# Expert loop: earlier first activation transpose on the tensor engine, and a re-timed order of low-part weight splits on the vector engine

A Trainium2 kernel in raw Bass, reviewed for correctness before it was run.

## The reference

~~~python
import math
import jax, jax.numpy as jnp
from jax import lax
import numpy as np
D_MODEL = 1024
BATCH = 1
SEQ = 1024
DEPTH = 1
DEC_BATCH = 8
DEC_SEQ = 4
PAST_LEN = 8192
PAGE_SIZE = 128
D_A = D_MODEL // 2
H_A = 4
DK = D_A // H_A
DV = D_A // H_A
D_B = D_MODEL - D_A
POOL_WINDOWS = (2, 4, 8, 16)
POOL_GROUP = D_B // len(POOL_WINDOWS)
POOL_HIST = max(POOL_WINDOWS) - 1
D_MIX = D_A + D_B
D_IN = 4 * D_A + D_B
CHUNK = 64
N_EXPERTS = 32
TOP_K = 4
D_FF = 1024
SWIGLU_LIMIT = 7.0
SWIGLU_ALPHA = 1.702
EPS = 1e-6
kernel_name = "hymba_hgrn2_pool_moe_adaln_step"
def rmsnorm(x, w):
    xf = x.astype(jnp.float32)
    y = xf * lax.rsqrt(jnp.mean(xf * xf, axis=-1, keepdims=True) + EPS) * w.astype(jnp.float32)
    return y.astype(x.dtype)
def hgrn2_mix(q, f_pre, i, g, lb, head_norm, S0):
    f32 = jnp.float32
    Bn, T, _ = q.shape
    f = lb.astype(f32) + (1.0 - lb.astype(f32)) * jax.nn.sigmoid(f_pre.astype(f32))
    logf = jnp.log(f)
    k = 1.0 - f
    qa = jax.nn.silu(q.astype(f32))
    def heads(a):
        return a.reshape(Bn, T, H_A, -1).transpose(0, 2, 1, 3)
    qh, kh, gh, vh = heads(qa), heads(k), heads(logf), heads(i.astype(f32))
    C = min(CHUNK, T)
    n = -(-T // C)
    pad = n * C - T
    def chunks(a):
        a = jnp.pad(a, ((0, 0), (0, 0), (0, pad), (0, 0)))
        return a.reshape(Bn, H_A, n, C, a.shape[-1]).transpose(2, 0, 1, 3, 4)
    mask = jnp.tril(jnp.ones((C, C), dtype=bool))[:, :, None]
    def step(S, inp):
        qc, kc, vc, gc = inp
        b = jnp.cumsum(gc, axis=2)
        o_inter = jnp.einsum('bhtk,bhkv->bhtv', qc * jnp.exp(b), S)
        diff = b[:, :, :, None, :] - b[:, :, None, :, :]
        decay = jnp.exp(jnp.where(mask, diff, -jnp.inf))
        A = jnp.einsum('bhtk,bhsk,bhtsk->bhts', qc, kc, decay)
        o = o_inter + jnp.einsum('bhts,bhsv->bhtv', A, vc)
        b_last = b[:, :, -1:, :]
        S_new = jnp.exp(b_last[:, :, 0, :, None]) * S + jnp.einsum(
            'bhsk,bhsv->bhkv', kc * jnp.exp(b_last - b), vc)
        return S_new, o
    S, o = lax.scan(step, S0.astype(f32), (chunks(qh), chunks(kh), chunks(vh), chunks(gh)))
    o = o.transpose(1, 2, 0, 3, 4).reshape(Bn, H_A, n * C, DV)[:, :, :T]
    o = o * lax.rsqrt(jnp.mean(o * o, axis=-1, keepdims=True) + EPS) * head_norm.astype(f32)[None, :, None, :]
    o = o.transpose(0, 2, 1, 3).reshape(Bn, T, D_A) * jax.nn.silu(g.astype(f32))
    return o.astype(q.dtype), S
def pool_mix(v, hist, start, w_pool, pool_scale):
    f32 = jnp.float32
    T = v.shape[1]
    full = jnp.concatenate([hist.astype(v.dtype), v], axis=1)
    cs = jnp.pad(jnp.cumsum(full.astype(f32), axis=1), ((0, 0), (1, 0), (0, 0)))
    pos = start + jnp.arange(T) + 1
    outs = []
    for gi, w in enumerate(POOL_WINDOWS):
        ch = slice(gi * POOL_GROUP, (gi + 1) * POOL_GROUP)
        s = cs[:, POOL_HIST + 1:POOL_HIST + 1 + T, ch] - cs[:, POOL_HIST + 1 - w:POOL_HIST + 1 - w + T, ch]
        cnt = jnp.minimum(pos, w).astype(f32)[None, :, None]
        d = s / cnt - v[:, :, ch].astype(f32)
        outs.append(jnp.einsum('btc,cd->btd', d, w_pool[gi].astype(f32)))
    y = jnp.concatenate(outs, axis=-1) * pool_scale.astype(f32)
    return y.astype(v.dtype), full[:, -POOL_HIST:]
def moe(h, w_router, b_router, w_gu, b_gu, w_down, b_down):
    shp = h.shape
    hf = h.reshape(-1, shp[-1])
    n = hf.shape[0]
    logits = (hf @ w_router + b_router).astype(jnp.float32)
    top_val, top_idx = lax.top_k(logits, TOP_K)
    probs = jax.nn.softmax(top_val, axis=-1)
    flat_e = top_idx.reshape(-1)
    flat_tok = jnp.arange(n * TOP_K) // TOP_K
    order = jnp.argsort(flat_e)
    e_sorted = flat_e[order]
    tok_sorted = flat_tok[order]
    group_sizes = jnp.bincount(flat_e, length=N_EXPERTS).astype(jnp.int32)
    xs = hf[tok_sorted]
    gu = lax.ragged_dot(xs, w_gu, group_sizes) + b_gu[e_sorted]
    gate = jnp.minimum(gu[:, :D_FF], SWIGLU_LIMIT)
    up = jnp.clip(gu[:, D_FF:], -SWIGLU_LIMIT, SWIGLU_LIMIT)
    act = gate * jax.nn.sigmoid(SWIGLU_ALPHA * gate) * (up + 1.0)
    out = lax.ragged_dot(act.astype(w_down.dtype), w_down, group_sizes) + b_down[e_sorted]
    out = out * probs.reshape(-1)[order][:, None].astype(out.dtype)
    y = jax.ops.segment_sum(out, tok_sorted, num_segments=n)
    return y.reshape(shp).astype(h.dtype)
def layer(x, c, S0, hist, start, lb, w_ada, b_ada, norm1, norm2, w_in, hgrn_norm,
          w_pool, pool_scale, w_out, w_router, b_router, w_gu, b_gu, w_down, b_down):
    mod = (jax.nn.silu(c) @ w_ada + b_ada)[:, None, :]
    sh1, sc1, g1, sh2, sc2, g2 = jnp.split(mod, 6, axis=-1)
    h = rmsnorm(x, norm1) * (1 + sc1) + sh1
    u = h @ w_in
    q, f_pre, i, g, v = jnp.split(u, [D_A, 2 * D_A, 3 * D_A, 4 * D_A], axis=-1)
    o_a, S = hgrn2_mix(q, f_pre, i, g, lb, hgrn_norm, S0)
    o_b, new_hist = pool_mix(v, hist, start, w_pool, pool_scale)
    mix = jnp.concatenate([o_a, o_b], axis=-1) @ w_out
    x = x + g1 * mix
    h2 = rmsnorm(x, norm2) * (1 + sc2) + sh2
    x = x + g2 * moe(h2, w_router, b_router, w_gu, b_gu, w_down, b_down)
    return x, S, new_hist
def setup_inputs(seed: int = 0) -> dict:
    key = jax.random.key(seed)
    ks = jax.random.split(key, 24)
    f32 = jnp.float32
    nrm = lambda k, shp, s: jax.random.normal(k, shp, f32) * s
    return {
        "x_prompt": nrm(ks[0], (BATCH, SEQ, D_MODEL), 1.0),
        "x_sample": nrm(ks[1], (DEC_BATCH, DEC_SEQ, D_MODEL), 1.0),
        "state_hgrn": nrm(ks[2], (DEPTH, DEC_BATCH, H_A, DK, DV), 0.5),
        "state_pool": nrm(ks[3], (DEPTH, DEC_BATCH, POOL_HIST, D_B), 1.0),
        "c_prompt": nrm(ks[4], (BATCH, D_MODEL), 1.0),
        "c_sample": nrm(ks[5], (DEC_BATCH, D_MODEL), 1.0),
        "w_ada": nrm(ks[6], (DEPTH, D_MODEL, 6 * D_MODEL), 0.5 * D_MODEL ** -0.5),
        "b_ada": nrm(ks[7], (DEPTH, 6 * D_MODEL), 0.02),
        "norm1": 1.0 + nrm(ks[8], (DEPTH, D_MODEL), 0.02),
        "norm2": 1.0 + nrm(ks[9], (DEPTH, D_MODEL), 0.02),
        "w_in": nrm(ks[10], (DEPTH, D_MODEL, D_IN), D_MODEL ** -0.5),
        "lower_bounds": nrm(ks[11], (DEPTH + 1, D_A), 0.5),
        "hgrn_norm": 1.0 + nrm(ks[12], (DEPTH, H_A, DV), 0.02),
        "w_pool": nrm(ks[13], (DEPTH, len(POOL_WINDOWS), POOL_GROUP, POOL_GROUP), POOL_GROUP ** -0.5),
        "pool_scale": 1.0 + nrm(ks[14], (DEPTH, D_B), 0.1),
        "w_out": nrm(ks[15], (DEPTH, D_MIX, D_MODEL), D_MIX ** -0.5),
        "w_router": nrm(ks[16], (DEPTH, D_MODEL, N_EXPERTS), D_MODEL ** -0.5),
        "b_router": nrm(ks[17], (DEPTH, N_EXPERTS), 0.01),
        "w_gu": nrm(ks[18], (DEPTH, N_EXPERTS, D_MODEL, 2 * D_FF), D_MODEL ** -0.5),
        "b_gu": nrm(ks[19], (DEPTH, N_EXPERTS, 2 * D_FF), 0.02),
        "w_down": nrm(ks[20], (DEPTH, N_EXPERTS, D_FF, D_MODEL), D_FF ** -0.5),
        "b_down": nrm(ks[21], (DEPTH, N_EXPERTS, D_MODEL), 0.02),
        "final_norm": 1.0 + nrm(ks[22], (D_MODEL,), 0.02),
    }
def reference(x_prompt, x_sample, state_hgrn, state_pool, c_prompt, c_sample, w_ada, b_ada,
              norm1, norm2, w_in, lower_bounds, hgrn_norm, w_pool, pool_scale, w_out,
              w_router, b_router, w_gu, b_gu, w_down, b_down, final_norm):
    lbs = jnp.cumsum(jax.nn.softmax(lower_bounds.astype(jnp.float32), axis=0), axis=0)
    yp, ys = x_prompt, x_sample
    S0_prompt = jnp.zeros((x_prompt.shape[0], H_A, DK, DV), jnp.float32)
    hist_prompt = jnp.zeros((x_prompt.shape[0], POOL_HIST, D_B), x_prompt.dtype)
    Sp_l, Hp_l, Ss_l, Hs_l = [], [], [], []
    for l in range(DEPTH):
        params = (w_ada[l], b_ada[l], norm1[l], norm2[l], w_in[l], hgrn_norm[l], w_pool[l],
                  pool_scale[l], w_out[l], w_router[l], b_router[l], w_gu[l], b_gu[l],
                  w_down[l], b_down[l])
        yp, Sp, Hp = layer(yp, c_prompt, S0_prompt, hist_prompt, 0, lbs[l], *params)
        ys, Ss, Hs = layer(ys, c_sample, state_hgrn[l], state_pool[l], PAST_LEN, lbs[l], *params)
        Sp_l.append(Sp.astype(state_hgrn.dtype))
        Hp_l.append(Hp.astype(state_pool.dtype))
        Ss_l.append(Ss.astype(state_hgrn.dtype))
        Hs_l.append(Hs.astype(state_pool.dtype))
    y_prompt = rmsnorm(yp, final_norm)
    y_sample = rmsnorm(ys, final_norm)
    return (y_prompt, y_sample, jnp.stack(Sp_l), jnp.stack(Hp_l), jnp.stack(Ss_l), jnp.stack(Hs_l))
_drawn_inputs = setup_inputs
def setup_inputs(seed=0):
    import zlib
    import numpy as np
    out = dict(_drawn_inputs(seed))
    spreads = {}
    factors = {'norm1': 3.156,
     'norm2': 3.0,
     'hgrn_norm': 5.531,
     'b_router': 20.056,
     'b_gu': 8.0,
     'b_down': 42.403,
     'final_norm': 7.897}
    for name, (base, spread) in spreads.items():
        noise = np.random.default_rng([zlib.crc32(name.encode()), seed]).standard_normal(out[name].shape)
        drawn = base * np.exp(spread * noise) if base else spread * noise
        out[name] = __import__('jax').numpy.asarray(drawn.astype(out[name].dtype))
    for name, factor in factors.items():
        out[name] = (out[name] * factor).astype(out[name].dtype)
    return out
~~~

## The kernel before

This version passed the check below.

Parts that the change does not touch are left out, as marked.

~~~python
from contextlib import ExitStack
import concourse.bass as bass
from concourse import mybir
F32 = mybir.dt.float32
F32R = mybir.dt.float32r
BF16 = mybir.dt.bfloat16
I32 = mybir.dt.int32
U32 = mybir.dt.uint32
ALU = mybir.AluOpType
ACT = mybir.ActivationFunctionType
AX = mybir.AxisListType.X
P = 128
D = 1024
KT = D // P
H = 4
HW = H * P
D_IN = 4 * HW + HW
WINDOWS = (2, 4, 8, 16)
HIST = max(WINDOWS) - 1
NTOK = 1024
NB, TS = 8, 4
NS = NB * TS
TILES = NTOK // P
NT = NTOK + NS
NC = 1 + NB
MODS = 6
SH1, SC1, G1, SH2, SC2, G2 = range(MODS)
E = 32
TOPK = 4
FF = 1024
FT = FF // P
LIMIT = 7.0
ALPHA = 1.702
EPS = 1e-6
ITEM = P
TAILS = (32, 64)
TAIL = max(TAILS)
PARTS = 3
REGION = 12 * ITEM
SLOTS = E * REGION
GROUP, BLOCK = 6, 36
ITEMS = -(-(E + NT * TOPK // ITEM) // BLOCK) * BLOCK
ROWS = NT + P
IDLE = 1 + len(TAILS)
BLOCKS = (1, 2, 4, 8, 16, 32, 64)
BLOCKS_S = (1, 2)
CHUNKS = TILES // 2
USLOTS = 3
STEPS = 12
AHEAD_ADA = ((0, 7), (1, 3), (1, 7), (2, 3))
AHEAD_MOD = ((1, 1), (1, 5), (2, 1), (2, 5))
TILE_ADA = (0, 1, 4, 6)
TILE_MOD = (2, 3, 5, 6)
class Signals(dict):
# ... lines 55 to 57 left out
    def __missing__(self, name):
        self[name] = self.nc.alloc_semaphore(f"{self.phase}_{name}")
# ... lines 60 to 65 left out
def mixing(nc, a, scratch, out, keep):
    s = Signals(nc, "mix")
    with ExitStack() as ctx:
        def sb(name, shape, dt=F32):
            return ctx.enter_context(nc.sbuf_tensor(name, shape, dt))
# ... lines 71 to 95 left out
        RAMP = max(WINDOWS)
# ... lines 97 to 121 left out
        with ExitStack() as early:
            def at_first(name, shape, dt=F32):
                return early.enter_context(nc.sbuf_tensor(name, shape, dt))
# ... lines 125 to 127 left out
        with ExitStack() as ahead:
            def at_ahead(name, shape, dt=F32):
                return ahead.enter_context(nc.sbuf_tensor(name, shape, dt))
# ... lines 131 to 142 left out
        A = sb("A", [P, HW])
        S = sb("S", [P, HW])
# ... lines 145 to 157 left out
        PANELS = [2 * m + half for m in (SC1, SH1, G1, SC2, SH2, G2) for half in range(2)]
        EARLY, BEFORE = 4, 8
# ... lines 160 to 172 left out
        T0, T1, L0, L1, X0, X1, X2, X3 = (ctx.enter_context(nc.psum_tensor(n, [P, 512], F32))
# ... lines 174 to 199 left out
        NV = H * NB * (HIST + TS)
# ... lines 201 to 206 left out
        BLOCKS_FQ = 2 * H * CHUNKS
# ... lines 208 to 395 left out
        LV = len(BLOCKS) + 1
        PRE = 2
        @block.tensor
        def _(pe):
# ... lines 400 to 542 left out
            def project_out_sample(t):
                pe.wait_ge(s["oT"], t + 1)
                pe.wait_ge(s["pool_y"], t + 1)
                W = D // H
# ... lines 547 to 736 left out
        def _(act):
# ... lines 738 to 781 left out
            def gate_fq(n):
                N = width(n // (2 * H))
# ... lines 784 to 983 left out
        def _(dve):
# ... lines 985 to 1125 left out
            def residual_sample():
                W = D // H
# ... lines 1128 to 1356 left out
            M = ITEMS + 2
# ... lines 1358 to 1643 left out
def experts(nc, a, scratch, out, keep):
    s = Signals(nc, "moe")
    GU, GRAINS, RING = 2 * KT, 3 * KT, 8
    ORDER = [(kt, b) for kt in range(4) for b in range(2)] + [(kt, b) for b in range(2) for kt in range(4, KT)]
    TAILED = {6: (0, 1, 2), 11: (3, 4, 5, 6, 7)}
    FREED = [max(ORDER.index((kt, 1)), *(q for q, kts in TAILED.items() if kt in kts)) + 1 for kt in range(KT)]
    DN = KT // 2
    FOOT = 4
    with ExitStack() as ctx:
        def sb(name, shape, dt=F32):
            return ctx.enter_context(nc.sbuf_tensor(name, shape, dt))
        def ps(name):
            return ctx.enter_context(nc.psum_tensor(name, [P, 512], F32))
        raw = [w[:, 2 * c:2 * c + 2, :] for w in (keep["w_out"], keep["spare"]) for c in range(KT // 2)] + [sb(f"raw{c}", [P, 2, 1024]) for c in range(KT, KT + DN)]
        hi = [sb(f"hi{j}", [P, 2, 512], F32R) for j in range(RING)]
        lo = [sb(f"lo{j}", [P, 2, 512], F32R) for j in range(RING)]
        table = sb("table", [1, (ITEMS + 2) * 3], I32)
        identm = keep["ident"]
# ... lines 1662 to 1690 left out
        ALL = TILES + 1
        tiles = [(t, NS if t == TILES else P) for t in range(ALL)]
        pdense = keep["pdense"]
        late = [raw[c][:, half, :] for c in range(RING // 2, KT + DN) for half in range(2)]
        early = [raw[c][:, half, :] for c in range(RING // 2) for half in range(2)]
        x1 = late[0:ALL]
        gate2, fnorm, gate2_s, bdown = late[ALL], late[ALL + 1], late[ALL + 2], late[ALL + 3]
        bdown_g = early[7]
        acc = late[ALL + 4:] + early
        FIRST = len(late) - ALL - 4
        STACK = 3 * E
# ... lines 1702 to 1738 left out
        def chunk(q):
            return ORDER[q][0] if q < GU else KT + (q - GU) // 2
        def part(T, u):
            return slice(None) if T == TAILS[0] else u
# ... lines 1743 to 1746 left out
        def grain(q):
            if q < GU:
                return raw[chunk(q)][:, :, ORDER[q][1] * 512:(ORDER[q][1] + 1) * 512]
            return raw[chunk(q)][:, q % 2, :].rearrange("p (u n) -> p u n", u=2)
# ... lines 1751 to 1756 left out
        def _(sp):
# ... lines 1758 to 1772 left out
            def wait_freed(i, c):
                if c < KT:
                    wait_used(sp, i, FREED[c] - 1)
                else:
                    wait_used(sp, i, GU + max(FOOT, 2 * (c - KT) + 1))
            def reload(i, e_next, c):
                wait_freed(i, c)
                load(e_next, c)
            def item(i):
                e_next = field(sp, i + 1, 1, E - 1)
                for c in range(RING // 2):
                    reload(i, e_next, c)
                with sp.If(field(sp, i + 1, 0, IDLE) < IDLE):
                    for c in range(RING // 2, KT + DN):
                        reload(i, e_next, c)
                with sp.Else():
                    for k in range(ALL + 4):
                        if k % 2 == 0:
                            wait_freed(i, RING // 2 + k // 2)
                        rows_of(k)
            def rows_of(k):
# ... lines 1794 to 1885 left out
                    pool.wait_ge(s["idx"], i * 112 + 224)
                    pool.sem_inc(s["met"], 1)
            def item(i, tail):
                with pool.If(field(pool, i + 1, 0, IDLE) < IDLE):
                    scatter(i, tail, "y_out", False)
                with pool.Else():
                    scatter(i, tail, "last", True)
            per_class(pool, item, head)
            pool.wait_ge(s["rows"], 32)
            for t, T in tiles[:TILES]:
                pool.wait_ge(s[f"acc{t}"], 16)
                pool.tensor_tensor(acc[t][0:T, :], acc[t][0:T, :], gate2[0:T, :], ALU.mult).then_inc(s["gated"], 1)
        @block.tensor
        def _(pe):
            def transpose_rows(item, half, bank=pt[1]):
                if half == 0:
                    pe.wait_ge(s["xg"], item * 16 + 16)
                elif bank is pt[1]:
                    pe.wait_ge(s["xlo"], item * 2 + 1)
                for c in range(4):
                    last = pe.transpose(bank[:, c * P:(c + 1) * P], xg[:, (half * 4 + c) * P:(half * 4 + c + 1) * P], identm[:, :])
                last.then_inc(s["x_ps"], 1)
            def transpose_act(i, b):
                pe.wait_ge(s["act"], i * 2 + b + 1)
                for c in range(4):
                    last = pe.transpose(pt[0][:, c * P:(c + 1) * P], act1[:, (b * 4 + c) * P:(b * 4 + c + 1) * P], identm[:, :])
                last.then_inc(s["aT_ps"], 1)
            def down_hi(kt, n):
                q = GU + kt
                pe.matmul(py[n][:, :], aT[:, kt, 0, :], hi[q % RING][:, n, :], start=(kt == 0), stop=False)
                pe.matmul(py[n][:, :], aT[:, kt, 0, :], lo[q % RING][:, n, :], start=False, stop=False)
            def down_lo(kt, n):
                return pe.matmul(py[n][:, :], aT[:, kt, 1, :], hi[(GU + kt) % RING][:, n, :], start=False, stop=(kt == KT - 1))
            def tail_rows(i, T):
                pe.wait_ge(s["xg_t"], i * 16 + 16)
                pe.sem_inc(s["met"], 1)
                for kt in range(KT):
                    last = pe.transpose(pt[0][:, kt * T:(kt + 1) * T], xg_t[0:T, kt * P:(kt + 1) * P], identm[0:T, 0:T])
                last.then_inc(s["xt_ps"], 1)
            def tail_bias(T):
                W = per_group(T)
                for u in range(W // 256):
                    for g in range(P // T):
                        pe.matmul(py[u][g * T:(g + 1) * T, :], sel[:, 0:T],
                                  bgu[:, :].rearrange("e (u n) -> e u n", u=2)[:, part(T, u), g * W:(g + 1) * W], start=True, stop=False)
            def tail_up(kt, T):
                W = per_group(T)
                for u in range(W // 256):
                    for g in range(P // T):
                        last = pe.matmul(py[u][g * T:(g + 1) * T, :], xs_t[:, kt * T:(kt + 1) * T], raw[kt][:, part(T, u), g * W:(g + 1) * W],
                                         start=False, stop=(kt == KT - 1))
                return last
            def tail_act(i, T):
                pe.wait_ge(s["act_t"], i + 1)
                for c in range(per_group(T) // P):
                    last = pe.transpose(pg[0][0][:, c * P:(c + 1) * P], act_t[:, c * P:(c + 1) * P], identm[:, :])
                last.then_inc(s["aTt_ps"], 1)
            def tail_down(kt, T):
                W = per_group(T)
                g, c = kt // (W // P), kt % (W // P)
                for n in range(P // T):
                    last = pe.matmul(pg[1][0][n * T:(n + 1) * T, 0:W], aT_t(T)[:, c, g * T:(g + 1) * T],
                                     raw[KT + kt // 2][:, kt % 2, n * W:(n + 1) * W], start=(kt == 0), stop=(kt == KT - 1))
                return last
            def down_tail(i, T):
                for c in range(DN):
                    pe.wait_ge(s[f"raw{KT + c}"], i * 16 + 16)
                for k in range(KT):
                    last = tail_down(k, T)
                return last
            HEAD = 4
            def bias(i, b):
                if b == 0:
                    pe.wait_ge(s["sel"], i + 1)
                    pe.wait_ge(s["xlo"], i * 2 + 2)
                    pe.wait_ge(s["y_t"], i + 1)
                pe.wait_ge(s["up"], i * 2 + 1 + b)
                for u in range(2):
                    pe.matmul(pg[u][b][:, :], sel[:, :], bgu[:, u * FF + b * 512:u * FF + (b + 1) * 512], start=True, stop=False)
            def up_grain(i, q):
                kt, b = ORDER[q]
                pe.wait_ge(s["lo"], i * GRAINS + q + 1)
                wh, wl = hi[q % RING], lo[q % RING]
                for u in range(2):
                    pe.matmul(pg[u][b][:, :], xs[:, kt, 0, :], wh[:, u, :], start=False, stop=False)
                    pe.matmul(pg[u][b][:, :], xs[:, kt, 0, :], wl[:, u, :], start=False, stop=False)
                for u in range(2):
                    last = pe.matmul(pg[u][b][:, :], xs[:, kt, 1, :], wh[:, u, :], start=False, stop=(kt == KT - 1))
                last.then_inc(s["used"], 1)
            def down_grain(i, kt):
                pe.wait_ge(s["lo"], i * GRAINS + GU + kt + 1)
                for n in range(2):
                    down_hi(kt, n)
                if kt % 4 == 0:
                    pe.wait_ge(s["alo"], i * 2 + kt // 4 + 1)
                for n in range(2):
                    last = down_lo(kt, n)
                last.then_inc(s["used"], 1)
            def head(i):
                for q in range(HEAD):
                    if q < 2:
                        bias(i, q)
                    up_grain(i, q)
            def item(i, tail):
                if tail:
                    tail_rows(i, tail)
                else:
                    for name in ("xt_ps", "gt_mm", "aTt_ps", "yt_mm"):
                        pe.sem_inc(s[name], 1)
                for q in range(HEAD, GU):
                    if tail and q in TAILED:
                        pe.wait_ge(s["lo"], i * GRAINS + q + 1)
                    if tail and q == min(TAILED):
                        pe.wait_ge(s["xt"], i + 1)
                        pe.wait_ge(s["y0"], i + 1)
                        pe.wait_ge(s["y1"], i + 1)
                        pe.sem_inc(s["met"], 1)
                        tail_bias(tail)
                    if tail:
                        for k in TAILED.get(q, ()):
                            last = tail_up(k, tail)
                        if q == GU - 5:
                            last.then_inc(s["gt_mm"], 1)
                    up_grain(i, q)
                transpose_act(i, 0)
                if tail:
                    tail_act(i, tail)
                transpose_rows(i + 1, 0)
                pe.wait_ge(s["aT"], i * 2 + 1)
                pe.wait_ge(s["y0"], i + 1)
                pe.wait_ge(s["y1"], i + 1)
                for kt in range(FOOT):
                    if kt == 2:
                        transpose_act(i, 1)
                    if kt == 3:
                        transpose_rows(i + 1, 1)
                    down_grain(i, kt)
                pe.wait_ge(s["aT"], i * 2 + 2)
                if tail:
                    pe.wait_ge(s["aT_t"], i + 1)
                    down_tail(i, tail).then_inc(s["yt_mm"], 1)
            def foot(i):
                for kt in range(FOOT, KT - 2):
                    down_grain(i, kt)
                pe.wait_ge(s["lo"], i * GRAINS + GRAINS)
                for n in range(2):
                    for kt in (KT - 2, KT - 1):
                        down_hi(kt, n)
                        last = down_lo(kt, n)
                        if n and kt == KT - 2:
                            last.then_inc(s["used"], 1)
                    last.then_inc(s[f"y_mm{n}"], 1)
            def run_in(count):
                for k in range(count):
                    pe.matmul(pg[k % 2][1][:, 0:P], identm[:, :], identm[:, :], start=True, stop=True)
            run_in(15)
            for half in range(2):
                transpose_rows(0, half, pt[1 - half])
            run_in(10)
            pe.wait_ge(s["b_in"], 16)
            pe.wait_ge(s["table"], 16)
            per_class(pe, item, head, foot)
            for t, T in tiles:
                for g in range(1 if t == TILES else 3):
                    last = pe.matmul(ppT[t // 4][g * E:(g + 1) * E, t % 4 * P:t % 4 * P + T], pdense[0:T, t, :], identm[0:T, 0:T], start=True, stop=True)
                if t % 4 == 3 or t == TILES:
                    last.then_inc(s["pT_ps"], 1)
            def residual_rows(t, T):
                pe.wait_ge(s[f"x1{t}"], 16)
                if t == 0:
                    pe.wait_ge(s["act_end"], 1)
                if t == 1:
                    pe.wait_ge(s["pT"], 3)
                    pe.wait_ge(s["pT_lo"], 2)
                if t == 3:
                    pe.wait_ge(s["dve_end"], 1)
                if t >= 4:
                    pe.wait_ge(s["sum"], t - 3)
                for c in range(2):
                    pe.matmul(z[t % 4][c][0:T, :], identm[0:T, 0:T], x1[t][0:T, c * 512:(c + 1) * 512], start=True, stop=False)
            def bias_rows(t, T):
                if t == 0:
                    pe.wait_ge(s["bd_hi"], 1)
                    pe.wait_ge(s["bd_lo"], 1)
                if t % 4 == 0 and t < TILES:
                    pe.wait_ge(s["pT_lo"], t // 4 + 1)
                for c in range(2):
                    if t < TILES:
                        left, right = pT[t // 4][:, t % 4 * P:(t % 4 + 1) * P], bd[0:STACK, c, :]
                    else:
                        left, right = pT[2][:, :], bdown[0:E, c * 512:(c + 1) * 512]
                    last = pe.matmul(z[t % 4][c][0:T, :], left, right, start=(t == TILES), stop=True)
                last.then_inc(s["bias"], 1)
            residual_rows(*tiles[0])
            for t in range(1, TILES):
                residual_rows(*tiles[t])
                bias_rows(*tiles[t - 1])
            bias_rows(*tiles[TILES - 1])
            pe.wait_ge(s["sum"], TILES - 3)
            bias_rows(*tiles[TILES])
        @block.scalar
        def _(act):
            def split_hi(i, q):
                act.wait_ge(s[f"raw{chunk(q % GRAINS)}"], (i + q // GRAINS) * 16 + 16)
                if q >= RING:
                    wait_used(act, i, q - RING)
                act.activation(hi[q % RING][:, :, :], grain(q % GRAINS), ACT.Copy).then_inc(s["hi"], 1)
            def rows_hi(item, half, bank=pt[1]):
                act.wait_ge(s["x_ps"], item * 2 + half + 1)
                act.activation(xs[:, half * 4:half * 4 + 4, 0, :], bank[:, :].rearrange("p (k t) -> p k t", k=4), ACT.Copy).then_inc(s["xhi"], 1)
            def squash(i, b):
                act.wait_ge(s["gate"], i * 2 + b + 1)
                act.activation(sig[:, :], gate[:, :], ACT.Sigmoid, scale=ALPHA).then_inc(s["sig"], 1)
            def act_cols(i, b):
                act.wait_ge(s["aT_ps"], i * 2 + b + 1)
                act.activation(aT[:, b * 4:b * 4 + 4, 0, :], pt[0][:, :].rearrange("p (k t) -> p k t", k=4), ACT.Copy).then_inc(s["aT"], 1)
            def item(i, tail):
                act.activation(spark[:, 1:2], spark[:, 0:1], ACT.Sigmoid)
                if tail:
                    act.wait_ge(s["xt_ps"], i + 1)
                    act.activation(xs_t[:, 0:KT * tail], pt[0][:, 0:KT * tail], ACT.Copy).then_inc(s["xt"], 1)
                for q in range(RING, GU + 3):
                    split_hi(i, q)
                if not tail:
                    for name in ("xt", "sig_t", "aT_t", "y_t"):
                        act.sem_inc(s[name], 1)
                if tail:
                    act.wait_ge(s["gate_t"], i + 1)
                    act.activation(sig[:, 0:per_group(tail)], gate[:, 0:per_group(tail)], ACT.Sigmoid, scale=ALPHA).then_inc(s["sig_t"], 1)
                squash(i, 0)
                for q in range(GU + 3, GU + 5):
                    split_hi(i, q)
                act_cols(i, 0)
                if tail:
                    act.wait_ge(s["aTt_ps"], i + 1)
                    act.activation(aT_t(tail), pg[0][0][:, 0:per_group(tail)].rearrange("p (c t) -> p c t", t=P), ACT.Copy).then_inc(s["aT_t"], 1)
                squash(i, 1)
                rows_hi(i + 1, 0)
                split_hi(i, GU + 5)
                split_hi(i, GU + 6)
                act_cols(i, 1)
                rows_hi(i + 1, 1)
                split_hi(i, GU + 7)
                if tail:
                    act.wait_ge(s["yt_mm"], i + 1)
                    T, W = tail, per_group(tail)
                    for n in range(P // T):
                        last = act.activation(pair[0:T, n * W:(n + 1) * W], pg[1][0][n * T:(n + 1) * T, 0:W], ACT.Copy)
                    last.then_inc(s["y_t"], 1)
                for q in range(RING - 2):
                    split_hi(i, GRAINS + q)
                act.wait_ge(s["y_mm0"], i + 1)
                act.wait_ge(s["y_out"], i * 32 + 32)
                act.activation(y[:, 0:512], py[0][:, :], ACT.Copy).then_inc(s["y0"], 1)
                act.wait_ge(s["y_mm1"], i + 1)
                act.activation(y[:, 512:1024], py[1][:, :], ACT.Copy).then_inc(s["y1"], 1)
                for q in range(RING - 2, RING):
                    split_hi(i, GRAINS + q)
            act.wait_ge(s["spark"], 1)
            act.sem_inc(s["y0"], 1)
            act.sem_inc(s["y_t"], 1)
            for q in range(5):
                split_hi(0, q)
            for half in range(2):
                rows_hi(0, half, pt[1 - half])
            for q in range(5, RING):
                split_hi(0, q)
            act.wait_ge(s["table"], 16)
            per_class(act, item)
            act.activation(spark[:, 1:2], spark[:, 0:1], ACT.Sqrt).then_inc(s["act_end"], 1)
            act.wait_ge(s["dve_end"], 1)
            for j in range(3):
                act.wait_ge(s["pT_ps"], j + 1)
                n, rows = (4 * P, STACK) if j < 2 else (NS, E)
                act.activation(pT[j][:, 0:n], ppT[j][0:rows, 0:n], ACT.Copy).then_inc(s["pT"], 1)
            act.wait_ge(s["bdown_g"], 1)
            act.activation(bd[0:STACK, :, :], bdown_g[0:STACK, :].rearrange("p (c n) -> p c n", c=2), ACT.Copy).then_inc(s["bd_hi"], 1)
            act.wait_ge(s["epsc"], 1)
            for t, T in tiles:
                act.wait_ge(s["sum"], t + 1)
                act.activation(sq[0:T, :], acc[t][0:T, :], ACT.Square, accum_out=ss[0:T, t:t + 1]).then_inc(s["ss"], 1)
                act.wait_ge(s["ss"], t + 1)
                act.activation(r[0:T, t:t + 1], ss[0:T, t:t + 1], ACT.Sqrt, scale=1.0 / D, bias=eps[0:T, :]).then_inc(s["root"], 1)
        @block.vector
        def _(dve):
            def split_lo(i, q):
                dve.wait_ge(s["hi"], i * GRAINS + q + 1)
                dve.tensor_tensor(lo[q % RING][:, :, :], grain(q % GRAINS), hi[q % RING][:, :, :].bitcast(F32), ALU.subtract).then_inc(s["lo"], 1)
            def rows_lo(item, half, bank=pt[1]):
                dve.wait_ge(s["xhi"], item * 2 + half + 1)
                dve.tensor_tensor(xs[:, half * 4:half * 4 + 4, 1, :], bank[:, :].rearrange("p (k t) -> p k t", k=4),
                                  xs[:, half * 4:half * 4 + 4, 0, :].bitcast(F32), ALU.subtract).then_inc(s["xlo"], 1)
            def swiglu(i, b):
                wait_used(dve, i, (GU - 4 if b == 0 else GU) - 1)
                if b:
                    dve.wait_ge(s["act"], i * 2 + 1)
                else:
                    dve.wait_ge(s["act_t"], i + 1)
                    dve.wait_ge(s["pair_free"], i + 1)
                dve.tensor_scalar(gate[:, :], pg[0][b][:, :], LIMIT, None, ALU.min).then_inc(s["gate"], 1)
                dve.tensor_scalar(up[:, :], pg[1][b][:, :], -LIMIT, LIMIT, ALU.max, ALU.min).then_inc(s["up"], 1)
                dve.wait_ge(s["sig"], i * 2 + b + 1)
                dve.wait_ge(s["wgt"], i + 1)
                dve.scalar_tensor_tensor(out=gate[:, :], in0=gate[:, :], scalar=wgt[:, 0:1], in1=sig[:, :],
                                         op0=ALU.mult, op1=ALU.mult).then_inc(s["glu"], 1)
                dve.wait_ge(s["glu"], i * 2 + b + 1)
                dve.wait_ge(s["up"], i * 2 + b + 3)
                if b:
                    dve.wait_ge(s["aTt_ps"], i + 1)
                dve.scalar_tensor_tensor(out=act1[:, b * 512:(b + 1) * 512], in0=up[:, :], scalar=1.0, in1=gate[:, :],
                                         op0=ALU.add, op1=ALU.mult).then_inc(s["act"], 1)
            def swiglu_tail(i, T):
                W = per_group(T)
                gate_ps = py[0][:, 0:W]
                up_ps = py[0][:, W:2 * W] if T == TAILS[0] else py[1][:, :]
                weight = wgt[:, 1:2] if T == TAILS[0] else wgt[:, 2:3]
                dve.wait_ge(s["gt_mm"], i + 1)
                dve.wait_ge(s["pair_free"], i + 1)
                dve.tensor_scalar(gate[:, 0:W], gate_ps, LIMIT, None, ALU.min).then_inc(s["gate_t"], 1)
                dve.tensor_scalar(up[:, 0:W], up_ps, -LIMIT, LIMIT, ALU.max, ALU.min).then_inc(s["up_t"], 1)
                dve.wait_ge(s["sig_t"], i + 1)
                dve.wait_ge(s["wgt"], i + 1)
                dve.scalar_tensor_tensor(out=gate[:, 0:W], in0=gate[:, 0:W], scalar=weight, in1=sig[:, 0:W],
                                         op0=ALU.mult, op1=ALU.mult).then_inc(s["glu_t"], 1)
                dve.wait_ge(s["glu_t"], i + 1)
                dve.wait_ge(s["up_t"], i + 1)
                dve.scalar_tensor_tensor(out=act_t[:, 0:W], in0=up[:, 0:W], scalar=1.0, in1=gate[:, 0:W],
                                         op0=ALU.add, op1=ALU.mult).then_inc(s["act_t"], 1)
            def act_lo(i, b):
                dve.wait_ge(s["aT"], i * 2 + b + 1)
                dve.tensor_tensor(aT[:, b * 4:b * 4 + 4, 1, :], pt[0][:, :].rearrange("p (k t) -> p k t", k=4),
                                  aT[:, b * 4:b * 4 + 4, 0, :].bitcast(F32), ALU.subtract).then_inc(s["alo"], 1)
            def select(item, e=None):
                if e is None:
                    e = field(dve, item, 1, E - 1)
                dve.tensor_copy(sel[:, :].unsqueeze(1), eye[:, bass.ds(e, 1)].unsqueeze(2).broadcast_to([P, 1, P])).then_inc(s["sel"], 1)
            def weights(item):
                dve.wait_ge(s["nxt"], item + 1)
                dve.sem_inc(s["met_w"], 1)
                for k, rows in enumerate((nxt, nxt_t, nxt_u)):
                    last = dve.tensor_copy(wgt[:, k:k + 1], rows[:, 2:3].bitcast(F32))
                last.then_inc(s["wgt"], 1)
            def head(i):
                for q in range(RING, GU + 3):
                    split_lo(i, q)
            def item(i, tail):
                if tail:
                    swiglu_tail(i, tail)
                else:
                    for name in ("gate_t", "up_t", "glu_t", "act_t"):
                        dve.sem_inc(s[name], 1)
            def foot(i):
                swiglu(i, 0)
                for q in range(GU + 3, GU + 5):
                    split_lo(i, q)
                act_lo(i, 0)
                swiglu(i, 1)
                rows_lo(i + 1, 0)
                split_lo(i, GU + 5)
                split_lo(i, GU + 6)
                act_lo(i, 1)
                rows_lo(i + 1, 1)
                select(i + 1)
                dve.wait_ge(s["act"], i * 2 + 2)
                weights(i + 1)
                split_lo(i, GU + 7)
                for q in range(RING):
                    split_lo(i, GRAINS + q)
            dve.memset(spark[:, 0:1], 0.0).then_inc(s["spark"], 1)
            dve.sem_inc(s["y1"], 1)
            dve.sem_inc(s["up"], 2)
            for j in range(PARTS):
                dve.tensor_copy(eye[j * E:(j + 1) * E, :], identm[j * E:(j + 1) * E, j * E:(j + 1) * E])
            dve.memset(eye[PARTS * E:P, :], 0.0)
            dve.memset(bgu[PARTS * E:P, :], 0.0)
            dve.engine_nop().then_inc(s["eye"], 1)
            for q in range(5):
                split_lo(0, q)
            dve.wait_ge(s["eye"], 1)
            select(0, 0)
            for half in range(2):
                rows_lo(0, half, pt[1 - half])
            for q in range(5, RING):
                split_lo(0, q)
            dve.wait_ge(s["table"], 16)
            weights(0)
            per_class(dve, item, head, foot)
            dve.engine_nop().then_inc(s["dve_end"], 1)
            dve.memset(eps[:, :], EPS).then_inc(s["epsc"], 1)
            dve.wait_ge(s["rows"], 32)
            dve.wait_ge(s["bdown"], 48)
            dve.wait_ge(s["act_end"], 1)
            dve.wait_ge(s["dve_end"], 1)
            dve.tensor_tensor(bdown_g[0:STACK, :], bdown[0:STACK, :], gate2[0:STACK, :], ALU.mult).then_inc(s["bdown_g"], 1)
            for j in range(2):
                dve.wait_ge(s["pT"], j + 1)
                third = pT[j][2 * E:STACK, :]
                dve.tensor_tensor(third, ppT[j][2 * E:STACK, :], third.bitcast(F32), ALU.subtract).then_inc(s["pT_lo"], 1)
            dve.wait_ge(s["bd_hi"], 1)
            second = bd[E:2 * E, :, :]
            dve.tensor_tensor(second, bdown_g[E:2 * E, :].rearrange("p (c n) -> p c n", c=2), second.bitcast(F32), ALU.subtract).then_inc(s["bd_lo"], 1)
            def gated(t, T):
                dve.wait_ge(s["bias"], t + 1)
                dve.wait_ge(s["gated"], t + 1)
                for c in range(2):
                    cut = slice(c * 512, (c + 1) * 512)
                    last = dve.tensor_tensor(acc[t][0:T, cut], acc[t][0:T, cut], z[t % 4][c][0:T, :], ALU.add)
                last.then_inc(s["sum"], 1)
            def gated_sample(t, T):
                dve.wait_ge(s[f"acc{t}"], 16)
                dve.wait_ge(s["bias"], t + 1)
                for c in range(2):
                    cut = slice(c * 512, (c + 1) * 512)
                    last = dve.tensor_tensor(acc[t][0:T, cut], acc[t][0:T, cut], z[t % 4][c][0:T, :], ALU.add)
                last.then_inc(s["biased"], 1)
                dve.wait_ge(s["rows_s"], 16 * NB)
                dve.wait_ge(s["biased"], 1)
                dve.tensor_tensor(acc[t][0:T, :], acc[t][0:T, :], gate2_s[0:T, :], ALU.mult).then_inc(s["gated_s"], 1)
                dve.wait_ge(s[f"x1{t}"], 16)
                dve.wait_ge(s["gated_s"], 1)
                dve.tensor_tensor(acc[t][0:T, :], acc[t][0:T, :], x1[t][0:T, :], ALU.add).then_inc(s["sum"], 1)
            def normed(t, T):
                dve.wait_ge(s["root"], t + 1)
                dve.reciprocal(r[0:T, t:t + 1], r[0:T, t:t + 1]).then_inc(s["r"], 1)
                dve.wait_ge(s["r"], t + 1)
                if t >= 3:
                    dve.wait_ge(s[f"out{t % 3}"], 16 * (t // 3))
                dve.scalar_tensor_tensor(out=res[t % 3][0:T, :], in0=acc[t][0:T, :], scalar=r[0:T, t:t + 1], in1=fnorm[0:T, :],
                                         op0=ALU.mult, op1=ALU.mult).then_inc(s["res"], 1)
            for t in range(2):
                gated(*tiles[t])
            for t in range(2, ALL):
                if t < TILES:
                    gated(*tiles[t])
                else:
                    gated_sample(*tiles[t])
                normed(*tiles[t - 2])
            for t in range(ALL - 2, ALL):
                normed(*tiles[t])
def build(nc, a, out):
    def dram(name, shape, dt=F32):
        return nc.dram_tensor(name, shape, dt, kind="Internal").ap()
    scratch = {
        "mod": dram("mod", (NC, MODS * D)),
        "x1": dram("x1_rows", (NT, D)),
        "h2": dram("h2_rows", (NT, D)),
        "slots": dram("slots", (SLOTS, 3), I32),
        "table": dram("item_table", (ITEMS + 2, 3), I32),
        "acc": dram("moe_rows", (ROWS, D)),
        "fq": dram("fq_tiles", (2, TILES, P, HW)),
        "fqs": dram("fq_sample", (2, P, H * NS)),
        "hT": dram("h_tiles", (TILES, P, KT * P)),
        "hTs": dram("h_sample", (P, KT * NS)),
        "bias": dram("bias_parts", (PARTS * E, 2 * FF), BF16),
    }
    with ExitStack() as ctx:
        keep = {
            "pdense": ctx.enter_context(nc.sbuf_tensor("pdense", [P, TILES + 1, E], F32)),
            "ident": ctx.enter_context(nc.sbuf_tensor("ident", [P, P], F32)),
            "idx": ctx.enter_context(nc.sbuf_tensor("idx", [P, 3], I32)),
            "idx_u": ctx.enter_context(nc.sbuf_tensor("idx_u", [P, 3], I32)),
        }
        with nc.sbuf_tensor("ada_w", [P, 4, KT, HW], F32) as ada_w:
            keep["ada_w"] = ada_w
        with nc.sbuf_tensor("fq", [P, 2, 2, KT, HW], F32R) as fq:
            keep["fq"] = fq
        for name in ("w_out", "spare"):
            keep[name] = ctx.enter_context(nc.sbuf_tensor(name, [P, KT, D], F32))
        mixing(nc, a, scratch, out, keep)
        experts(nc, a, scratch, out, keep)
OUTPUTS = {
    "y_p": (1, NTOK, D), "y_s": (NB, TS, D), "S_p": (1, 1, H, P, P), "H_p": (1, 1, HIST, HW),
    "S_s": (1, NB, H, P, P), "H_s": (1, NB, HIST, HW),
}
def kernel(**inputs):
# ... lines 2361 to 2365 left out
    for name, value in inputs.items():
        arrays["in_" + name] = np.ascontiguousarray(value)
        a[name] = nc.dram_tensor("in_" + name, arrays["in_" + name].shape, F32, kind="ExternalInput").ap()
    out = {name: nc.dram_tensor("out_" + name, shape, F32, kind="ExternalOutput").ap() for name, shape in OUTPUTS.items()}
# ... lines 2370 to 2373 left out
~~~

## The change

The change tightens the hand-over between the up and down projections of an expert item. The tensor engine transposes the first activation half before the last up grain rather than after all of them, so the scalar engine can copy those columns while that grain still runs. The vector engine does one split fewer before the first SwiGLU and spreads the remaining down-projection splits around `act_lo` and `rows_lo`, so the activation low parts are ready sooner.

~~~diff
--- before.py
+++ after.py
@@ -1992,8 +1992,10 @@
                 else:
                     for name in ("xt_ps", "gt_mm", "aTt_ps", "yt_mm"):
                         pe.sem_inc(s[name], 1)
                 for q in range(HEAD, GU):
+                    if q == GU - 1:
+                        transpose_act(i, 0)
                     if tail and q in TAILED:
                         pe.wait_ge(s["lo"], i * GRAINS + q + 1)
                     if tail and q == min(TAILED):
                         pe.wait_ge(s["xt"], i + 1)
@@ -2006,9 +2008,8 @@
                             last = tail_up(k, tail)
                         if q == GU - 5:
                             last.then_inc(s["gt_mm"], 1)
                     up_grain(i, q)
-                transpose_act(i, 0)
                 if tail:
                     tail_act(i, tail)
                 transpose_rows(i + 1, 0)
                 pe.wait_ge(s["aT"], i * 2 + 1)
@@ -2225,9 +2226,9 @@
                 for k, rows in enumerate((nxt, nxt_t, nxt_u)):
                     last = dve.tensor_copy(wgt[:, k:k + 1], rows[:, 2:3].bitcast(F32))
                 last.then_inc(s["wgt"], 1)
             def head(i):
-                for q in range(RING, GU + 3):
+                for q in range(RING, GU + 2):
                     split_lo(i, q)
             def item(i, tail):
                 if tail:
                     swiglu_tail(i, tail)
@@ -2235,17 +2236,19 @@
                     for name in ("gate_t", "up_t", "glu_t", "act_t"):
                         dve.sem_inc(s[name], 1)
             def foot(i):
                 swiglu(i, 0)
-                for q in range(GU + 3, GU + 5):
+                for q in range(GU + 2, GU + 4):
                     split_lo(i, q)
                 act_lo(i, 0)
                 swiglu(i, 1)
                 rows_lo(i + 1, 0)
+                split_lo(i, GU + 4)
+                act_lo(i, 1)
                 split_lo(i, GU + 5)
-                split_lo(i, GU + 6)
-                act_lo(i, 1)
                 rows_lo(i + 1, 1)
+                for q in range(GU + 6, GU + 8):
+                    split_lo(i, q)
                 select(i + 1)
                 dve.wait_ge(s["act"], i * 2 + 2)
                 weights(i + 1)
                 split_lo(i, GU + 7)
~~~

## The check

The check is the build for the chip, then a run in the instruction-level simulator with its race detector on. The run must end, and the outputs must be finite and agree with the reference within bounds. The ways it can end:

A. it passes
B. a data race: two accesses to the same memory (SBUF, PSUM or DRAM) that nothing orders, a PSUM bank conflict among them
C. a semaphore race: a wait that different increments can meet, or an increment or clear that is not ordered with a wait and can change what the wait sees
D. deadlock or hang: instructions wait on each other for ever, whether the build finds the cycle, the simulator stops, or the run times out
E. NaN or inf turns up in an output or on the way
F. wrong values: finite, but they differ from the reference by more than the check allows
G. a read of memory that was never written or still holds another tile's data, or an access out of bounds
H. the build refuses the kernel: no space, an operand or instruction that the hardware rules do not allow, or a check of the builder such as low-precision accumulation
I. the chip stops the program with an error

## The review, before the run

Constants: GU = 16, GRAINS = 24, RING = 8, FOOT = 4.

**Count of `lo` increments per item (least trusted).** PE waits on `s["lo"]` at `i * GRAINS + q + 1`, so DVE must run `split_lo` exactly 24 times per item, in grain order.
- Before: grains 0–7 ahead; 8–18 in `head`; then 19, 20, 21, 22 and 23. That is 24.
- After: 0–7 ahead; 8–17 in `head`; 18, 19; 20; 21; then `for q in range(GU + 6, GU + 8)` gives 22 and 23.
- The old `split_lo(i, GU + 7)` after `weights(i + 1)` is still there, so grain 23 is split twice. The count is 25.

**The second write of `lo[7]`, item 0.** The first split of grain 23 raises `lo` to 24. PE's foot waits for exactly that: `pe.wait_ge(s["lo"], i * GRAINS + GRAINS)`. It then reads `lo[7]` in `down_hi(KT - 1, n)` for both n.

Meanwhile DVE runs `select`, waits on `act` ≥ 2 and `nxt` ≥ 2, then waits on `hi` ≥ 24, which is already met. It then rewrites `lo[7]`. None of these waits depends on PE's grain 23 matmuls. The write and the reads are unordered in the first item. The bytes would be the same, but a race detector does not excuse that.

**Other accesses of the duplicate.**
- It reads `hi[7]`. ACT refills that slot with grain 31 once PE has finished grain 23, without waiting for this extra read.
- It reads `raw[11]`. The sync engine reloads that after its `wait_freed` on PE progress, again without waiting for DVE's second read.

**Later items.** The surplus persists unless the counters are cleared. In item 1 the wait for grain q is met one split early, and by item i it is i splits early. PE then reads `hi`/`lo` slots still holding an older grain, so wrong sums would follow if nothing stopped the run. Surplus increments cannot starve a `wait_ge`, so they cause no hang.

**Moved `transpose_act(i, 0)`: safe.**
- It waits for `act` ≥ 2i+1. `swiglu(i, 0)` needs grain 11 consumed, and `pg[*][0]` is complete there because ORDER puts b=0 at grains 8–11.
- ACT reaches `squash(i, 0)` after grain 18, which needs only grain 10 consumed. Nothing needs grain 15, so there is no cycle.
- In a tail item `gt_mm` is incremented at q = 11, also before.
- `pt[0]`: ACT's earlier read into `xs_t` is closed by the `xt` wait at q = 6. The previous item's `act_lo(·, 1)` is closed by the `alo` wait at kt = 4.
- `tail_act` still overwrites `pg[0][0]` only after the wait on `act`.

**New DVE order: no deadlock found.**
- Down grains 0–3 need splits 16–19, all before or just after `swiglu(i, 0)`.
- `act_lo(i, 0)` needs `act_cols`, which ACT does after grain 20; that needs only grain 12 consumed.
- `transpose_act(i, 1)` waits for `swiglu(i, 1)`, which precedes split 20.
- `transpose_rows(i + 1, 1)` needs `rows_lo(i + 1, 0)`, also before split 20.
- `act_lo(i, 1)` needs ACT grains 21 and 22 (consumed 13, 14). Split 23 needs ACT grain 23 (consumed 15). All are available.

**Other items.**
- `pt[0]` between halves: `down_grain(0)` waits on `alo` before `transpose_act(i, 1)`. Safe.
- `gate`, `sig` and `act1` reuse: the waits are unchanged.
- Shapes, dtypes and allocations: unchanged, so a build refusal is unlikely.
- Semaphore race: every `lo` increment comes from DVE in program order. The fault shows in the memory that `lo` guards.
- NaN or unwritten memory: `lo[7]` is already written when the duplicate runs.

Chances: A 3%, B 87%, C 4%, D 2%, E 0.5%, F 2%, G 0.5%, H 0.5%, I 0.5%.
Forecast: B.

## The result

The version failed with a data race.

~~~text
RaceCondition: Single-core race (core 0)
WRITE(lo7) without proper synchronization with prior op WRITE(lo7) which is DVE instruction #907, but this WRITE is only synchronized with DVE instructions through #901.
Prior Instruction I-7831 : DVE TensorTensor wait:S[moe_hi]>=R[DVE_tmp_7828] out=[dt.float32r@lo7_set:[[1024, 128], [1, 1024]]] in=[dt.float32@raw11_set+1024:[[2048, 128], [1, 1024]], dt.float32@hi7_set:[[1024, 128], [1, 1024]]] op=AluOpType.subtract  update:S[moe_lo]++1
Current Instruction I-7863 : DVE TensorTensor wait:S[moe_hi]>=R[DVE_tmp_7828] out=[dt.float32r@lo7_set:[[1024, 128], [1, 1024]]] in=[dt.float32@raw11_set+1024:[[2048, 128], [1, 1024]], dt.float32@hi7_set:[[1024, 128], [1, 1024]]] op=AluOpType.subtract  update:S[moe_lo]++1
~~~

## The repair

A later version passed the same check. Against the failing version:

~~~diff
--- before.py
+++ after.py
@@ -2245,19 +2245,18 @@
                 split_lo(i, GU + 4)
                 act_lo(i, 1)
                 split_lo(i, GU + 5)
                 rows_lo(i + 1, 1)
                 for q in range(GU + 6, GU + 8):
                     split_lo(i, q)
                 select(i + 1)
                 dve.wait_ge(s["act"], i * 2 + 2)
                 weights(i + 1)
-                split_lo(i, GU + 7)
                 for q in range(RING):
                     split_lo(i, GRAINS + q)
             dve.memset(spark[:, 0:1], 0.0).then_inc(s["spark"], 1)
             dve.sem_inc(s["y1"], 1)
             dve.sem_inc(s["up"], 2)
             for j in range(PARTS):
                 dve.tensor_copy(eye[j * E:(j + 1) * E, :], identm[j * E:(j + 1) * E, j * E:(j + 1) * E])
             dve.memset(eye[PARTS * E:P, :], 0.0)
             dve.memset(bgu[PARTS * E:P, :], 0.0)
~~~

## Why

**The fault.** The change moved grain 23 into a new loop, `for q in range(GU + 6, GU + 8): split_lo(i, q)`, which runs grains 22 and 23. It left the old `split_lo(i, GU + 7)` after `weights(i + 1)`. With GU = 16, that call is grain 23 again. The vector engine therefore splits 25 grains per item where PE and ACT handle 24.

**Matching the message to the code.**
- `lo[q % RING]` with q = 23 and RING = 8 is `lo7`, and `hi[q % RING]` is `hi7`.
- `chunk(23)` is KT + (23 − 16) // 2 = 8 + 3 = 11. `q % 2` is 1, so `grain(23)` is the second half of `raw11`, printed as `raw11_set+1024`.
- The two printed instructions have the same output and inputs and raise the same `moe_lo`. Their waits name the same register, `R[DVE_tmp_7828]`.

They are the loop's split of grain 23 and the leftover one.

**Why nothing orders the pair.** An ordinary split may reuse its slot because its `hi` wait carries an order. PE waits on `lo` before it reads a grain. ACT, in `split_hi`, calls `wait_used` for the grain eight back before it refills `hi`. DVE then waits on `hi`. That chain covers DVE's own write eight grains earlier.

The duplicate waits for the same `hi` value as the first copy, so the wait proves nothing later than what the first copy already knew. Between the two copies stand `select(i + 1)`, the wait on `act` and `weights(i + 1)` with its wait on `nxt`. The `act` wait concerns `swiglu(i, 1)`, which precedes both copies. What raises `nxt` is in lines left out, but the message puts the order no later than #901. The `lo` increment of the first copy is never waited on by DVE. Program order on one engine did not satisfy the detector.

**The number #901.** This is an inference. If only DVE's tensor instructions are numbered and grain 23 is #907, counting back gives:
- grain 22: #906
- `rows_lo(i + 1, 1)`: #905
- grain 21: #904
- `act_lo(i, 1)`: #903
- grain 20: #902
- `rows_lo(i + 1, 0)`: #901

`rows_lo(i + 1, 0)` raises `xlo`. PE's `transpose_rows(i + 1, 1)` waits on it, ACT's `rows_hi` follows, and DVE waits on `xhi`. That chain reaches exactly that instruction, which agrees with "through #901".

**The repair.** It deletes the single leftover line `split_lo(i, GU + 7)` and nothing else. Grain 23 is then split once, the count is 24 again, and the pair in the message no longer exists. This is a cure rather than a silencing, because the surplus `lo` increment goes with it. The moved `transpose_act(i, 0)`, the shorter `head` and the new order of splits 18 to 22 all stay in the version that passed, so they do not cause the failure by themselves.

**Not settled.** The message shows one pair. Whether the detector would also report the duplicate against PE's reads of `lo7`, ACT's refill of `hi7` or the reload of `raw11` is not shown. Whether the surplus `lo` count accumulates over items depends on counter handling in lines left out. The message does not say which item raised it.

## On a chip

The reported pair alone writes the same values twice, as long as its inputs are still in place. By the code, harm is possible on a chip through the extra `lo` increment: if the counter carries over, PE can pass a later `lo` wait one split early and read a slot whose split is not yet written. Nothing makes ACT's refill of `hi7` or the reload of `raw11` wait for the duplicate's reads, so the duplicate can also leave wrong values in `lo7`. Both come after PE's use of grain 23, and the split of grain 31 overwrites `lo7`, so PE would read those values if it passes that later `lo` wait early. This rests on the code only; no chip run is shown.

## The review in hindsight

The review was right. The deciding step was counting `split_lo` calls per item in both versions: "The old `split_lo(i, GU + 7)` after `weights(i + 1)` is still there, so grain 23 is split twice. The count is 25." It also saw that the second `hi` wait "is already met", which is why that wait orders nothing.

There is one real flaw. It set the race between DVE's rewrite and PE's reads of `lo[7]`, and never listed the rewrite against DVE's own first write. The tool reported that write pair. The printed code pointed to it: the `hi` wait was already met and the `act` wait concerns an earlier instruction, so neither follows from the first copy's `lo` increment; the source of `nxt` is in lines left out. The letter was unaffected.

## What to carry to other kernels

When a change redistributes calls over a hand-unrolled schedule, write out the indices before and after and check that each occurs exactly once. A leftover call can both rewrite a buffer and add a semaphore increment. A wait for a semaphore value that an earlier instruction of the same engine has already waited for, with no reset of that semaphore between, gives no new order. The race detector can report two writes by one engine to the same buffer, even with the same data, so include same-engine pairs in the search.
